# A change to a kernel

A Trainium2 kernel in raw Bass. Each change is traced through the code before it is run; then its result is given, and at the end why.

## The inputs

From the reference program:

~~~python
D_MODEL = 1024
BATCH = 1
SEQ = 512
DEPTH = 2
QBLK = 128
NORM_EPS = 1e-6
ROPE_BASE = 10000.0
MAX_POS_OFFSET = 4096
A_HEADS = 8
A_HEAD_DIM = 64
IDX_HEADS = 4
IDX_DIM = 64
DSA_TOPK = 256
A_WIDTH = A_HEADS * A_HEAD_DIM
B_HEADS = 4
B_QK_DIM = 64
B_V_DIM = 128
RET_CHUNK = 128
B_WIDTH = B_HEADS * B_V_DIM
C_HEADS = 4
C_QK_DIM = 64
C_V_DIM = 128
C_WIDTH = C_HEADS * C_V_DIM
D_HEADS = 8
D_NOPE_DIM = 64
D_ROPE_DIM = 32
D_V_DIM = 64
D_Q_LORA = 256
D_KV_LORA = 128
D_WIDTH = D_HEADS * D_V_DIM
EVEN_MIX_WIDTH = A_WIDTH + B_WIDTH
ODD_MIX_WIDTH = C_WIDTH + D_WIDTH
EVEN_WIDTHS = (A_WIDTH, A_WIDTH, A_WIDTH, A_WIDTH,
               IDX_HEADS * IDX_DIM, IDX_DIM, IDX_HEADS,
               B_HEADS * B_QK_DIM, B_HEADS * B_QK_DIM,
               B_WIDTH, B_WIDTH)
ODD_WIDTHS = (C_HEADS * 2 * C_QK_DIM, C_HEADS * 2 * C_QK_DIM,
              C_WIDTH, C_WIDTH,
              D_Q_LORA, D_KV_LORA, D_ROPE_DIM, D_WIDTH)
EVEN_IN = sum(EVEN_WIDTHS)
DEPTH_2 = 1
def setup_inputs(seed=0):
    out = dict(first_inputs(seed))
    for name, value in second_inputs(seed + 1).items():
        if name != "x":
            out[name + "_2"] = value
    return out
def setup_inputs(seed=0):
    import zlib
    import numpy as np
    out = dict(_drawn_inputs(seed))
    spreads = {}
    factors = {'diff_subln': 24.474,
     'mla_q_norm': 8.0,
     'mla_kv_norm': 8.0,
     'ffn1_norm_2': 4.303,
     'mix_norm_2': 2.78,
     'hgrn_lb_logits_2': 5.255,
     'hgrn_out_norm_2': 6.952,
     'gdn_out_norm_2': 5.898,
     'ffn2_norm_2': 4.919}
    for name, (base, spread) in spreads.items():
        noise = np.random.default_rng([zlib.crc32(name.encode()), seed]).standard_normal(out[name].shape)
        drawn = base * np.exp(spread * noise) if base else spread * noise
        out[name] = __import__('jax').numpy.asarray(drawn.astype(out[name].dtype))
    for name, factor in factors.items():
        out[name] = (out[name] * factor).astype(out[name].dtype)
    return out
~~~

## The kernel

This version passes the check below. Parts that the changes do not touch are left out, as marked.

~~~python
from contextlib import ExitStack
import numpy as np
import concourse.bass as bass
from concourse import mybir
F32 = mybir.dt.float32
I32 = mybir.dt.int32
ALU = mybir.AluOpType
ACT = mybir.ActivationFunctionType
AX = mybir.AxisListType
P = 128
T = 512
NT = T // P
D = 1024
KD = D // P
# ... lines 15 to 26 left out
B_H, B_K, B_V = 4, 64, 128
# ... lines 28 to 47 left out
def constants():
# ... lines 49 to 62 left out
    gam = 1.0 - 2.0 ** (-5.0 - np.arange(B_H))
# ... lines 64 to 145 left out
class Program:
    def __init__(self, nc, ctx, A, out, stages):
# ... lines 148 to 166 left out
        sem = lambda name: ctx.enter_context(nc.semaphore(name))
        self.sem = sem
# ... lines 169 to 197 left out
        self.steps = {"dve": sem("dve_step"), "act": sem("act_step"), }
        self.step_n = {"dve": 0, "act": 0}
# ... lines 200 to 239 left out
        self.softplus_one = sem("softplus_one")
        self.squared = sem("squared")
# ... lines 242 to 250 stand in the diff
        self.lower_ready = sem("lower_ready")
        self.blocks_gathered = sem("blocks_gathered")
# ... lines 253 to 268 left out
        self.met = {}
# ... lines 270 to 282 left out
    def const(self, name, n=None):
        a, b = self.const_at[name]
        return self.consts[:, a:b]
# ... lines 286 to 299 left out
        bank = among[at % len(among)]
# ... lines 301 to 303 left out
    def bank(self, key):
        return self.psum[:, self.jobs[key][0], :]
    def turn(self, key):
        return self.jobs[key][1]
    def full_of(self, key):
        return self.bank_full[self.jobs[key][0]]
    def free_of(self, key):
        return self.bank_free[self.jobs[key][0]]
    def one_more(self, who):
        self.step_n[who] += 1
        return self.steps[who]
# ... lines 315 to 318 left out
        self.met[who] = self.met.get(who, 0) + 1
# ... lines 320 to 323 left out
def pe_transpose(K, pe, key, src, n_cols=P):
    bank = K.next_bank(key)
# ... lines 326 to 330 left out
def pe_token_major(K, pe, key, act, n_cols, k0=0, nk=KD, col=0, blk=None, started=False, tiles=range(NT)):
    slot = K.ring[:, blk % SLOTS]
    for t in tiles:
        bank = K.next_bank((key, t))
# ... lines 335 to 342 left out
def pe_feature_major(K, pe, key, act, cols, blk, started=False):
    slot = K.ring[:, blk % SLOTS]
    for n, c in enumerate(cols):
        bank = K.next_bank((key, n))
# ... lines 347 to 353 left out
def pe_square(K, pe, key, act, after=None):
# ... lines 355 to 358 left out
def pe_square_half(K, pe, key, act, blk, half, k0, nk, after=None):
    slot = K.ring[:, blk % SLOTS]
    for t in range(NT):
        bank = pe_fresh(K, pe, (key, half, t))
# ... lines 363 to 370 left out
    K.banks_in_turn = LOW_BANKS
# ... lines 372 to 375 left out
        bank = pe_fresh(K, pe, (key, 0, t))
# ... lines 377 to 380 left out
    K.banks_in_turn = HIGH_BANKS
# ... lines 382 to 389 left out
    K.banks_in_turn = ALL_BANKS
# ... lines 391 to 394 left out
def pair(ap):
    return ap.rearrange("p (q t) -> p q t", q=2)
def quarters(K, blk, nk, inner=None):
# ... lines 398 to 415 left out
def pe_seven(K, pe, key, blk, nk, act, weights, tokens, token_major, inner=None, late_tokens=False):
# ... lines 417 to 426 left out
        bank = pe_fresh(K, pe, (key, name))
# ... lines 428 to 442 left out
def dve_weight_sums(K, dve, blk, nk, weights, used, inner=None):
# ... lines 444 to 450 left out
    dve.tensor_tensor(w21, w11, w21, ALU.subtract).then_inc(K.one_more("dve"), 1)
    dve.tensor_tensor(s2, s1, w11, ALU.subtract).then_inc(K.one_more("dve"), 1)
    dve.wait_ge(K.steps["dve"], K.step_n["dve"])
    dve.tensor_tensor(s4, w12, s2, ALU.subtract).then_inc(K.weights_summed, 1)
def dve_token_sums(K, dve, act, nk, tokens, used=None, but_last=False):
# ... lines 456 to 460 left out
    dve.tensor_tensor(t1, x12, x11, ALU.subtract).then_inc(K.one_more("dve"), 1)
    dve.wait_ge(K.steps["dve"], K.step_n["dve"])
    dve.tensor_tensor(t2, x22, t1, ALU.subtract).then_inc(K.one_more("dve"), 1)
    if not but_last:
        dve.tensor_tensor(t3, x22, x12, ALU.subtract).then_inc(K.one_more("dve"), 1)
    dve.wait_ge(K.steps["dve"], K.step_n["dve"])
    dve.tensor_tensor(t4, t2, x21, ALU.subtract).then_inc(K.tokens_summed, 1)
def dve_last_token_sum(K, dve, act, nk, tokens, plain):
# ... lines 469 to 471 left out
    dve.tensor_tensor(t3, act[:, n:nk, HIGH], act[:, 0:n, HIGH], ALU.subtract).then_inc(K.tokens_summed, 1)
def dve_product(K, dve, key, name, out, other, op=ALU.add, scale=None, keep=False):
    key = (key, name)
    bank = K.bank(key)
    if len(out.shape) == 3:
        bank = pair(bank)
    dve.wait_ge(K.full_of(key), K.turn(key))
    if scale is None:
        ins = dve.tensor_tensor(out, other, bank, op)
    else:
        ins = dve.scalar_tensor_tensor(out, bank, scale, other, ALU.mult, ALU.add)
# ... lines 483 to 491 left out
def dve_seven_added(K, dve, key, quarter, copied, base, scale, between=None, finish=None):
# ... lines 493 to 515 left out
def dve_seven_fresh(K, dve, key, quarter, base, between=None):
# ... lines 517 to 527 left out
def mean_square(K, t, half=None):
    return K.stat[:, 128 + 2 * t:130 + 2 * t] if half is None else K.stat[:, 128 + 2 * t + half:129 + 2 * t + half]
def pe_next_norm(K, pe, s, same_banks=False):
    def turn(t):
        K.norm_n["pe"] += 1
        pe.wait_ge(K.diagonals, K.norm_n["pe"])
        for half in range(2):
            key = (s, "next", t, half)
            bank = K.next_bank(key, (K.jobs[((s, "out"), half, t)][0],) if same_banks else None)
            if K.turn(key) > 1:
                pe.wait_ge(K.free_of(key), K.turn(key) - 1)
            for c in range(4):
                kt = 4 * half + c
                last = pe.matmul(bank[:, c * P:(c + 1) * P], K.x_res[:, t, kt * P:(kt + 1) * P], K.diag[:, t % 2, :],
                                 start=True, stop=True)
            last.then_inc(K.full_of(key), 1)
    def after(t):
# ... lines 545 to 566 left out
        ins = act.activation(K.h_t[:, c, t * P:(t + 1) * P], K.bank(key)[:, c * P:(c + 1) * P], ACT.Copy,
                             scale=K.gains[:, gain + c:gain + c + 1])
# ... lines 569 to 584 left out
def dve_next_diagonal(K, dve, s, t):
# ... lines 586 to 588 left out
    dve.tensor_scalar(K.diag[:, t % 2, :], K.const("ident"), rate, None, ALU.mult).then_inc(K.diagonals, 1)
# ... lines 590 to 645 left out
def sp_setup_rest(K, sp):
# ... lines 647 to 651 left out
    for name, n in (("diff_subln", 128), ("hgrn_out_norm_2", 128), ("gdn_out_norm_2", 128), ("gdn_a_log_2", 16),
                    ("gdn_dt_bias_2", 16)):
        sp.dma_start(K.small_rows[:, at:at + n], K.A[name][0:1, :].to_broadcast([P, n])).then_inc(K.consts_landed, 16)
        at += n
    lam = K.A["diff_lambda"].rearrange("a b c -> a (b c)")
    sp.dma_start(K.small_rows[:, at:at + 256], lam.to_broadcast([P, 256])).then_inc(K.consts_landed, 16)
CONST_DMAS = 2 + 6
def pe_setup(K, pe, s):
# ... lines 660 to 662 left out
    bank = K.next_bank("gains")
    n = GAIN_COUNT
    pe.transpose(bank[:, 0:n], stage[0:n, 0, :], K.const("ident")[0:n, 0:n]).then_inc(K.full_of("gains"), 1)
    after = pe_next_norm(K, pe, "setup")
# ... lines 667 to 748 left out
        ins = dve.tensor_scalar(red[:, n, :], red[:, n, :], -3.1415925, None, ALU.max)
# ... lines 750 to 770 left out
    V = {}
# ... lines 772 to 783 left out
    V = ffn_views(K)
# ... lines 785 to 807 left out
    V = ffn_views(K)
# ... lines 809 to 821 left out
    before = ((s, FFN_BLOCKS - 1), "p2")
# ... lines 823 to 827 left out
        before = ((s, "out", n), "p2")
# ... lines 829 to 866 left out
    V = ffn_views(K)
# ... lines 868 to 926 left out
def over(ap, n, axis=1):
    shape = list(ap.shape)
    shape.insert(axis, n)
    return ap.unsqueeze(axis).to_broadcast(shape)
def attention_buffers(K, at):
    masked, at = K.carve(at, 2, T)
# ... lines 933 to 935 left out
def pe_attention(K, pe, tag, steps, bufs, beside=None):
# ... lines 937 to 969 left out
def act_attention(K, act, tag, steps, bufs, beside=None):
    masked, probs, probs_t = bufs
# ... lines 972 to 991 left out
def dve_attention(K, dve, tag, steps, bufs, beside=None):
    masked, _, _ = bufs
# ... lines 994 to 1077 left out
    V, e = {}, 0
# ... lines 1079 to 1081 left out
        V[name], e = K.carve(e, *shape)
# ... lines 1083 to 1088 left out
        V[name], e = K.carve(e, *shape)
# ... lines 1090 to 1097 left out
    steps = []
# ... lines 1099 to 1107 left out
EVEN_STREAMS = ("bqk", "bv", "ag", "bg")
# ... lines 1109 to 1113 left out
        bank = K.next_bank(key, HIGH_BANKS)
# ... lines 1115 to 1118 left out
def pe_even(K, pe, s):
    V = even_views(K)
    K.banks_in_turn = LOW_BANKS
# ... lines 1122 to 1124 left out
    bank = pe_fresh(K, pe, (s, "ik"))
# ... lines 1126 to 1132 left out
    bank = pe_fresh(K, pe, (s, "ik2"))
    pe.matmul(bank[64:128, :], K.const("ident")[0:64, 0:64], V["ik_t"][0:64, 0, :], start=True,
              stop=True).then_inc(K.full_of((s, "ik2")), 1)
    bank = pe_fresh(K, pe, (s, "iw"))
# ... lines 1137 to 1158 left out
    K.banks_in_turn = LOW_BANKS
    fill = (None for name in EVEN_STREAMS for _ in pe_stream_token(K, pe, (s, name), K.h_t))
    def beside(m):
        pe_take(fill, 4)
        K.banks_in_turn = SIDE_BANKS
# ... lines 1164 to 1180 left out
        K.banks_in_turn = LOW_BANKS
    pe_attention(K, pe, "a", even_steps(K, V), V["att"], beside)
    K.banks_in_turn = ALL_BANKS
# ... lines 1184 to 1194 left out
    bank = pe_fresh(K, pe, (s, "u", t))
# ... lines 1196 to 1204 left out
        bank = pe_fresh(K, pe, (s, "qk", t, par))
# ... lines 1206 to 1214 left out
        bank = pe_fresh(K, pe, (s, "r", t, par))
# ... lines 1216 to 1224 left out
    V = even_views(K)
# ... lines 1226 to 1296 left out
def dve_even(K, dve, s):
    V = even_views(K)
# ... lines 1299 to 1357 left out
    for t in range(NT):
        for h in range(B_H):
            n = t * B_H + h
            m = V["mixed"][:, t, 512 + h * P:512 + (h + 1) * P]
            dve.tensor_scalar(m, m, K.stat[:, 208 + 2 * n:209 + 2 * n], K.stat[:, 240 + n:241 + n],
                                            ALU.subtract, ALU.mult).then_inc(K.one_more("dve"), 1)
# ... lines 1364 to 1367 left out
        ins = dve.tensor_tensor(m, m, V["bg"][:, t, :], ALU.mult)
# ... lines 1369 to 1379 left out
    ins = dve.tensor_tensor(V["kz"][:, t, :].rearrange("p (h c) -> p h c", h=B_H),
                            k.rearrange("p (h c) -> p h c", h=B_H), over(K.const("zeta"), 64, 2), ALU.mult)
# ... lines 1382 to 1384 left out
    bank = K.bank((s, "u", t))
# ... lines 1386 to 1421 left out
    V, e = {}, 0
# ... lines 1423 to 1426 left out
        V[name], e = K.carve(e, *shape)
# ... lines 1428 to 1432 left out
        V[name], e = K.carve(e, *shape)
# ... lines 1434 to 1446 left out
    steps = []
# ... lines 1448 to 1458 left out
    steps = []
# ... lines 1460 to 1474 left out
def pe_odd(K, pe, s):
    V = odd_views(K)
# ... lines 1477 to 1496 left out
    K.banks_in_turn = LOW_BANKS
    fill = (None for name in ("cg", "dg") for _ in pe_stream_token(K, pe, (s, name), K.h_t))
# ... lines 1499 to 1517 left out
        K.banks_in_turn = SIDE_BANKS
# ... lines 1519 to 1529 left out
        K.banks_in_turn = LOW_BANKS
# ... lines 1531 to 1565 left out
def act_odd(K, act, s):
    V = odd_views(K)
    for t in range(NT):
        key = ((s, "lat"), t)
        act.wait_ge(K.full_of(key), K.turn(key))
        act.copy(V["lat"][:, t, :], K.bank(key)[:, 0:M_QL + M_KL + M_R]).then_inc(K.free_of(key), 1)
# ... lines 1572 to 1578 left out
    for name in ODD_BLOCKS:
        key = ((s, name), "p1")
        act.wait_ge(K.full_of(key), K.turn(key))
        act.copy(odd_quarter(V, name)(0, 0), pair(K.bank(key))).then_inc(K.free_of(key), 1)
# ... lines 1583 to 1595 left out
    def beside_mla(n):
        h = (n + 5) // 4
        if 2 <= h < M_H and n % 4 == 3:
            act.wait_ge(K.full_of((s, "q_t", h)), K.turn((s, "q_t", h)))
            act.copy(V["q_t"][0:M_Q, h % 4, :], K.bank((s, "q_t", h))[0:M_Q, :]).then_inc(K.free_of((s, "q_t", h)), 1)
        h = (n + 4) // 4
        if 2 <= h < M_H and n % 4 == 0:
            act.wait_ge(K.full_of((s, "k_t", h)), K.turn((s, "k_t", h)))
            act.copy(V["k_t"][0:M_Q, h % 4, :], K.bank((s, "k_t", h))[0:M_Q, :]).then_inc(K.free_of((s, "k_t", h)), 1)
# ... lines 1605 to 1629 left out
def act_odd_stream(K, act, s, V, tile):
# ... lines 1631 to 1633 left out
    act.copy(V[name][:, t, :], K.bank(key)).then_inc(K.free_of(key), 1)
# ... lines 1635 to 1638 left out
def act_latents_up(K, act, s, V):
    for t in range(NT):
        for n, (c0, c1) in enumerate(((0, 512), (512, 768))):
            key = (s, "uq", t, n)
            act.wait_ge(K.full_of(key), K.turn(key))
            act.copy(V["qd"][:, t, c0:c1], K.bank(key)[:, 0:c1 - c0]).then_inc(K.free_of(key), 1)
    for t in range(NT):
        for n in range(2):
# ... lines 1647 to 1651 left out
            act.copy(full, bank[:, :, 0:M_N]).then_inc(K.one_more("act"), 1)
            act.copy(values, bank[:, :, M_N:M_N + M_V]).then_inc(K.free_of(key), 1)
def dve_odd(K, dve, s):
    V = odd_views(K)
# ... lines 1656 to 1673 left out
    def beside_diff(n):
# ... lines 1675 to 1682 left out
        if n in range(8, 12):
# ... lines 1684 to 1689 left out
            dve.tensor_copy(full[:, :, M_N:M_Q], rope.to_broadcast([P, M_H, M_R])).then_inc(
# ... lines 1691 to 1736 left out
    V = {}
# ... lines 1738 to 1766 left out
    return V
def gdn_views(K, V):
# ... lines 1769 to 1775 stand in the diff
    for name, shape in (("state_s", (4, P)), ("decayed", (4, P)), ("resid", (4, P)), ("v_new", (4, P)),
                        ("q_state", (4, P)), ("kte", (2 * 4, P))):
        V[name], e = K.carve(e, *shape)
# ... lines 1779 to 1781 left out
        V[name], e = K.carve(e, n)
    V["diag"] = V["diag"].rearrange("p (u c) -> p u c", c=32)
    V["block"], V["block_t"] = (V["bm"][:, 512 * n:512 * n + 512].rearrange("p (u c) -> p u c", c=32) for n in range(2))
# ... lines 1785 to 1790 stand in the diff
    return ap.rearrange("p (n r m) -> p n r m", r=2, m=m)
def pe_mix(K, pe, s):
    V = mix_views(K)
    pe.wait_ge(K.taps_landed, 16)
    bank = pe_fresh(K, pe, (s, "taps"))
    pe.transpose(bank[:, 0:P], K.conv_w[:], K.const("ident")).then_inc(K.full_of((s, "taps")), 1)
# ... lines 1797 to 1802 left out
    for g in range(2):
        blk = K.next_block()
        pe.wait_ge(K.weight_landed[blk % SLOTS], K.landed_at[blk])
        pe_token_major(K, pe, (s, "hi", g), K.h_t, 512, blk=blk, tiles=HGRN_FIRST[g])
        rest = HGRN_REST[g]
        for lv in range(LEVELS + 1):
# ... lines 1809 to 1823 left out
            if lv < len(rest):
# ... lines 1825 to 1828 left out
                pe_token_major(K, pe, (s, name, g), K.h_t, 512, blk=blk, tiles=[t])
        pe.drain().then_inc(K.phase_met, 1)
        if g == 0:
            fill = pe_stream_feature(K, pe, (s, "hq", 1), K.h_t)
        else:
            fill = pe_stream_token(K, pe, (s, "gate_h", 0), K.h_t)
        pe_take(fill, 2 * KD)
        pe.wait_ge(K.phase_met, K.phase_end("pe"))
        pe_hgrn_states(K, pe, s, V, g, fill)
# ... lines 1838 to 1842 left out
        else:
            fill = pe_stream_token(K, pe, (s, "gate_h", 1), K.h_t)
            pe_take(fill, 2 * KD)
# ... lines 1846 to 1862 left out
    K.banks_in_turn = LOW_BANKS
# ... lines 1864 to 1890 left out
        bank = pe_fresh(K, pe, (s, "gab", t))
# ... lines 1892 to 1894 left out
def pe_hgrn_states(K, pe, s, V, g, fill):
    K.banks_in_turn = WORK_BANKS
    pe.wait_ge(K.hgrn_k_to_end, g + 1)
    for h in range(4):
        bank = pe_fresh(K, pe, (s, "ke", g, h))
# ... lines 1900 to 1914 left out
    pe_take(fill, KD)
    pe.wait_ge(K.hgrn_states, g + 1)
    for j in range(NT):
        bank = pe_fresh(K, pe, (s, "ho", g, j))
# ... lines 1919 to 1926 left out
    K.banks_in_turn = ALL_BANKS
# ... lines 1928 to 1932 left out
        bank = K.next_bank((key, n), FILL_BANKS)
# ... lines 1934 to 1947 left out
        bank = K.next_bank((key, t), FILL_BANKS)
# ... lines 1949 to 1957 left out
def pe_take(stream, n):
    for _ in range(n):
        next(stream, None)
def pe_fresh(K, pe, key):
    bank = K.next_bank(key)
    if K.turn(key) > 1:
        pe.wait_ge(K.free_of(key), K.turn(key) - 1)
    return bank
def pe_gdn(K, pe, s, V):
    K.banks_in_turn = SIDE_BANKS
    pe.wait_ge(K.gdn_decays, 1)
    bank = pe_fresh(K, pe, (s, "gam"))
# ... lines 1970 to 1976 stand in the diff
        pe_gdn_prepare(K, pe, s, V, g, fill)
        pe_gdn_inverse_and_state(K, pe, s, V, g, fill)
    pe_take(fill, NT * KD)
# ... lines 1980 to 1982 left out
    K.banks_in_turn = ALL_BANKS
LEAD, FIRST_LEAD = 12, 16
# ... lines 1985 to 1996 left out
def pe_gdn_prepare(K, pe, s, V, g, fill):
    c_qk = V["c_qk"][:, 4 * (g % 2):4 * (g % 2) + 4, :]
    for n in range(4):
# ... lines 2000 to 2010 stand in the diff
            ts = slice(j * P, (j + 1) * P)
# ... lines 2012 to 2014 left out
            last.then_inc(K.full_of((s, "kq", g, j)), 1)
# ... lines 2016 to 2022 stand in the diff
def gdn_squares(V, n):
    return V["sq" if n < 2 else "c_v"][:, n % 2, :]
# ... lines 2025 to 2035 stand in the diff
    pe.wait_ge(K.blocks_solved, 2 * g + 1)
    for p in range(2):
        bank = pe_fresh(K, pe, (s, "x5", g, p))
# ... lines 2039 to 2042 left out
    pe_take(fill, 4)
# ... lines 2044 to 2047 left out
    bank = pe_fresh(K, pe, (s, "t5", g))
# ... lines 2049 to 2051 left out
    for p in range(2):
        a, b = slice(64 * p, 64 * p + 32), slice(64 * p + 32, 64 * p + 64)
        bank = pe_fresh(K, pe, (s, "r5", g, p))
# ... lines 2055 to 2057 left out
    pe_take(fill, 4)
    pe.wait_ge(K.blocks_placed, 6 * g + 2)
    pe.wait_ge(K.free_of((s, "t5", g)), K.turn((s, "t5", g)))
    for p in range(2):
        bank = pe_fresh(K, pe, (s, "x6", g, p))
# ... lines 2063 to 2067 left out
    pe_take(fill, 4)
    pe.wait_ge(K.free_of((s, "r5", g, 1)), K.turn((s, "r5", g, 1)))
    pe.wait_ge(K.blocks_placed, 6 * g + 4)
    for p in range(2):
        pe.wait_ge(K.free_of((s, "x6", g, p)), K.turn((s, "x6", g, p)))
        bank = pe_fresh(K, pe, (s, "r6", g, p))
# ... lines 2074 to 2078 left out
    pe_take(fill, 4)
# ... lines 2080 to 2086 left out
    for j in range(NT):
        n = NT * g + j
        ts = slice(j * P, (j + 1) * P)
        if j:
            pe.wait_ge(K.free_of((s, "su", g, j - 1)), K.turn((s, "su", g, j - 1)))
            bank = pe_fresh(K, pe, (s, "ks", g, j))
# ... lines 2093 to 2102 left out
        bank = pe_fresh(K, pe, (s, "vn", g, j))
# ... lines 2104 to 2121 left out
        pe.wait_ge(K.products_ready, g + 1)
        bank = pe_fresh(K, pe, (s, "do", g, j))
# ... lines 2124 to 2129 left out
def act_mix(K, act, s):
    V = mix_views(K)
    act.wait_ge(K.full_of((s, "taps")), K.turn((s, "taps")))
    act.copy(K.conv_w[:], K.bank((s, "taps"))[:, 0:P]).then_inc(K.free_of((s, "taps")), 1)
    act.wait_ge(K.lb_shifted, 1)
    act.activation(V["lb"][:, 2:4, :], V["lb"][:, 0:2, :], ACT.Exp).then_inc(K.lb_exps, 1)
    for g in range(2):
# ... lines 2137 to 2143 left out
        if g == 0:
# ... lines 2145 to 2149 left out
            act.copy(K.stat[:, 72:73], K.stat[:, 73:74]).then_inc(K.hgrn_queries, 1)
# ... lines 2151 to 2153 left out
        for lv in range(LEVELS + 2):
            if lv < LEVELS:
                act.wait_ge(K.hgrn_diffs, g * LEVELS + lv + 1)
                w = V["w"][:, lv % 2, :]
                act.activation(w, w, ACT.Exp).then_inc(K.hgrn_decays, 1)
            for t in HGRN_TILES_AFTER[lv]:
                if t < NT:
                    act.wait_ge(K.full_of(((s, "hi", g), t)), K.turn(((s, "hi", g), t)))
                    act.copy(V["v"][:, t, :], K.bank(((s, "hi", g), t))).then_inc(K.free_of(((s, "hi", g), t)), 1)
# ... lines 2163 to 2169 left out
        act.activation(V["w"][:, 0, :], V["b"].rearrange("p h t -> p (h t)"), ACT.Exp).then_inc(K.one_more("act"), 1)
        act.activation(V["b_end"][:, 0, :], V["b"].rearrange("p h (c i) -> p (h c) i", i=CH)[:, :, CH - 1],
                                     ACT.Exp).then_inc(K.one_more("act"), 1)
        act.wait_ge(K.steps["act"], K.step_n["act"])
        act.activation(V["w"][:, 1, :], V["w"][:, 1, :], ACT.Exp).then_inc(K.hgrn_end_decays, 1)
        for h in range(4):
            act.wait_ge(K.full_of((s, "ke", g, h)), K.turn((s, "ke", g, h)))
            act.copy(V["k"][:, h, :], K.bank((s, "ke", g, h))).then_inc(K.free_of((s, "ke", g, h)), 1)
        if g == 0:
            act.wait_ge(K.hgrn_queries_used, 1)
            for h in range(4):
                act.wait_ge(K.full_of(((s, "hq", 1), h)), K.turn(((s, "hq", 1), h)))
                act.copy(V["q"][:, h, :], K.bank(((s, "hq", 1), h))).then_inc(K.free_of(((s, "hq", 1), h)), 1)
# ... lines 2183 to 2198 left out
    for kt in range(KD):
        act.wait_ge(K.full_of((s, "o_t", kt)), K.turn((s, "o_t", kt)))
        act.copy(V["o_t"][:, kt, :], K.bank((s, "o_t", kt))).then_inc(K.free_of((s, "o_t", kt)), 1)
        act.wait_ge(K.free_of((s, "o_t", kt)), K.turn((s, "o_t", kt)))
    act_gate(K, act, V["gate_y"], (s, "gate_h", 1), 1, (2, 3))
    for half in range(2):
        key = ((s, "y_h", half), "p1")
        act.wait_ge(K.full_of(key), K.turn(key))
        act.copy(V["y"][:, 0:2, half * BANK:half * BANK + HALF], pair(K.bank(key))).then_inc(K.free_of(key), 1)
        for t in range(NT) if half == 0 else ():
            key = (s, "gab", t)
            act.wait_ge(K.full_of(key), K.turn(key))
            act.copy(V["gd_raw"][:, t, :], K.bank(key)[:, 0:32]).then_inc(K.free_of(key), 1)
    act.drain().then_inc(K.phase_met, 1)
    act.wait_ge(K.phase_met, K.phase_end("act"))
    raw, gd = V["gd_raw"], V["gd"]
    act.wait_ge(K.softplus_in, 1)
    act.activation(gd[:, 2, :].rearrange("p (t v) -> p t v", t=NT), raw[:, :, 16:32], ACT.Sigmoid).then_inc(K.one_more("act"), 1)
    act.activation(gd[:, 3, :], gd[:, 1, :], ACT.Abs).then_inc(K.one_more("act"), 1)
    act.wait_ge(K.steps["act"], K.step_n["act"])
    act.activation(gd[:, 3, :], gd[:, 3, :], ACT.Exp, scale=-1.0).then_inc(K.one_more("act"), 1)
    act.activation(V["sc16"], K.small_rows[:, 384:400], ACT.Exp).then_inc(K.softplus_exp, 1)
    act.wait_ge(K.softplus_one, 1)
    act.activation(gd[:, 3, :], gd[:, 3, :], ACT.Ln).then_inc(K.softplus_ln, 1)
    act_gdn(K, act, s, V)
    for n in range(4):
        key = ((s, "y_g", n), "p1")
        act.wait_ge(K.full_of(key), K.turn(key))
        if n < 2:
            act.copy(V["y2"][:, 0:2, n * BANK:n * BANK + HALF], pair(K.bank(key))).then_inc(K.free_of(key), 1)
        else:
# ... lines 2230 to 2232 left out
            act.copy(V["copied2"], K.bank(key)).then_inc(K.free_of(key), 1)
    for kt in range(KD):
# ... lines 2235 to 2237 left out
        act.copy(K.h_t[:, kt, :], K.bank((s, "y_t", kt))).then_inc(K.free_of((s, "y_t", kt)), 1)
# ... lines 2239 to 2241 left out
def act_gate(K, act, dst, key, half, tiles=range(NT)):
    for t in tiles:
        act.wait_ge(K.full_of((key, t)), K.turn((key, t)))
        act.activation(dst[:, t, half * 512:(half + 1) * 512], K.bank((key, t)), ACT.Sigmoid).then_inc(K.free_of((key, t)), 1)
# ... lines 2246 to 2251 stand in the diff
            act_gdn_pad(K, act, s, V, 0, n)
        if n:
# ... lines 2254 to 2271 left out
def act_gdn_pad(K, act, s, V, g, n):
# ... lines 2273 to 2277 left out
    act.copy(V["pad"][:, n % 2, 3:T + 3], K.bank(key)).then_inc(K.one_more("act"), 1)
# ... lines 2279 to 2302 left out
def act_gdn_outputs(K, act, s, V, g):
# ... lines 2304 to 2306 left out
    for n in range(4):
        dst = V["og_s"][:, n, :] if g < 3 else V["og_t"][:, 12 + n, :]
        act.wait_ge(K.full_of((s, "og_t", g, n)), K.turn((s, "og_t", g, n)))
# ... lines 2310 to 2319 stand in the diff
        key = (s, "sums", g, n)
        act.wait_ge(K.full_of(key), K.turn(key))
        act.activation(gdn_squares(V, n), K.bank(key), ACT.Ln, bias=K.eps[:, 0:1]).then_inc(K.free_of(key), 1)
    for n in range(4):
        key = (s, "sums", g, n)
        act.wait_ge(K.free_of(key), K.turn(key))
        act.activation(gdn_squares(V, n), gdn_squares(V, n), ACT.Exp, scale=-0.5).then_inc(K.inverse_norms, 1)
    if g:
        act_gdn_outputs(K, act, s, V, g - 1)
    act_gdn_decay(K, act, s, V, g, 0)
# ... lines 2330 to 2340 stand in the diff
    act_gdn_pad(K, act, s, V, g, 7)
# ... lines 2342 to 2347 left out
def act_gdn_values(K, act, s, V, g, n):
    act.wait_ge(K.full_of((s, "v_tok", g, n)), K.turn((s, "v_tok", g, n)))
    src = K.bank((s, "v_tok", g, n)).rearrange("p (t c) -> p t c", t=NT)
    act.copy(V["v_tok"][:, :, n * P:(n + 1) * P], src).then_inc(K.free_of((s, "v_tok", g, n)), 1)
def act_gdn_inverse_and_state(K, act, s, V, g):
    key = (s, "x5", g, 0)
    act.wait_ge(K.full_of(key), K.turn(key))
    act.copy(V["x5"][32:64].rearrange("p u c -> p (u c)"), K.bank(key)[32:64, :]).then_inc(K.free_of(key), 1)
# ... lines 2356 to 2366 left out
    act.copy(V["x6"][64:128, 0:8, :].rearrange("p u c -> p (u c)"), K.bank(key)[64:128, :]).then_inc(K.free_of(key), 1)
# ... lines 2368 to 2377 left out
    for j in range(NT):
        col = j * 16 + 4 * g
        if j:
# ... lines 2381 to 2384 left out
            for v in range(4):
                ins = act.activation(V["q_state"][:, v, :], K.bank(key)[:, v * P:(v + 1) * P], ACT.Copy,
                                     scale=V["gd"][:, 4, col + v:col + v + 1])
# ... lines 2388 to 2391 left out
        act.copy(V["v_new"].rearrange("p v t -> p (v t)"), K.bank(key)).then_inc(K.free_of(key), 1)
# ... lines 2393 to 2406 left out
def act_gdn_keys_to_end(K, act, s, V, g, j):
    if g or j >= 2:
        before = (g, j - 2) if j >= 2 else (g - 1, j + 2 if j == 0 else 1)
# ... lines 2410 to 2413 left out
    col = j * 16 + 4 * g
    for v in range(4):
        ins = act.activation(V["kte"][:, 4 * (j % 2) + v, :], V["k_tok"][:, j, (v // 2) * P:(v // 2 + 1) * P], ACT.Copy,
                             scale=V["gd"][:, 6, col + v:col + v + 1])
# ... lines 2418 to 2428 left out
def dve_mix(K, dve, s):
    V = mix_views(K)
# ... lines 2431 to 2433 left out
    dve.tensor_tensor(lb[:, 0, :], K.gains[:, l0:l0 + 8], lb[:, 4, :], ALU.subtract).then_inc(K.one_more("dve"), 1)
    dve.wait_ge(K.steps["dve"], K.step_n["dve"])
    dve.tensor_tensor(lb[:, 1, :], K.gains[:, l0 + 8:l0 + 16], lb[:, 4, :], ALU.subtract).then_inc(K.lb_shifted, 1)
# ... lines 2437 to 2444 left out
    for g in range(2):
# ... lines 2446 to 2464 left out
        def diffs(lv):
# ... lines 2466 to 2468 left out
            dve.tensor_tensor(wh[:, :, 1, :], bh[:, :, 1, :], ref, ALU.subtract).then_inc(K.one_more("dve"), 1)
            dve.wait_ge(K.steps["dve"], K.step_n["dve"])
            dve.tensor_tensor(wh[:, :, 0, :], ref, bh[:, :, 0, :], ALU.subtract).then_inc(K.hgrn_diffs, 1)
        def scores(lv):
            for h in range(4):
# ... lines 2474 to 2478 left out
                if lv == 0:
                    dve.tensor_tensor(dst, bank, over(mask, NT), ALU.mult).then_inc(K.free_of(key), 1)
                else:
                    dve.copy_predicated(dst, over(mask.bitcast(I32), NT), bank).then_inc(K.free_of(key), 1)
# ... lines 2483 to 2503 left out
        dve.tensor_tensor(V["w"][:, 1, :].rearrange("p (c i) -> p c i", i=CH),
                                 ends[:, :, CH - 1:CH].to_broadcast([P, 4 * NC, CH]), ends, ALU.subtract).then_inc(K.hgrn_to_end, 1)
# ... lines 2506 to 2551 left out
    raw, gd = V["gd_raw"], V["gd"]
    g4 = lambda i: gd[:, i, :].rearrange("p (t v) -> p t v", t=NT)
    dve.tensor_tensor(g4(1), raw[:, :, 0:16], over(K.small_rows[:, 400:416], NT), ALU.add).then_inc(K.softplus_in, 1)
    dve.wait_ge(K.softplus_exp, 1)
    dve.tensor_scalar(gd[:, 3, :], gd[:, 3, :], 1.0, None, ALU.add).then_inc(K.softplus_one, 1)
    dve.wait_ge(K.softplus_ln, 1)
    dve.scalar_tensor_tensor(gd[:, 3, :], gd[:, 1, :], 0.0, gd[:, 3, :], ALU.max, ALU.add).then_inc(K.one_more("dve"), 1)
    dve.wait_ge(K.steps["dve"], K.step_n["dve"])
    dve.tensor_tensor(g4(3), g4(3), over(V["sc16"], NT), ALU.mult).then_inc(K.one_more("dve"), 1)
    dve.wait_ge(K.steps["dve"], K.step_n["dve"])
    dve.tensor_scalar(gd[:, 0, :], gd[:, 3, :], -1.0, None, ALU.mult).then_inc(K.gdn_decays, 1)
# ... lines 2563 to 2596 left out
def dve_head_norm(K, dve, o, col, gain, gate, squares, n_squares, done):
# ... lines 2598 to 2600 left out
    for t in range(NT):
        for h in range(4):
            n = t * 4 + h
            x = o[:, t, col + h * P:col + (h + 1) * P]
# ... lines 2605 to 2607 left out
    for t in range(NT):
        x = o[:, t, col:col + 512]
        ins = dve.tensor_tensor(x, x, gate[:, t, :], ALU.mult)
# ... lines 2611 to 2615 left out
def dve_gdn(K, dve, s, V):
    gd = V["gd"]
    dve.memset(V["pad"][:, :, 0:3], 0.0).then_inc(K.delta_entered, 1)
    dve.wait_ge(K.free_of((s, "gam")), K.turn((s, "gam")))
    dve.tensor_scalar(gd[:, 7, :], gd[:, 4, :], -1.0, None, ALU.mult).then_inc(K.one_more("dve"), 1)
    dve.tensor_tensor(gd[:, 6, :], gd[:, 6, :], gd[:, 2, :], ALU.mult).then_inc(K.one_more("dve"), 1)
# ... lines 2622 to 2628 left out
def dve_gdn_conv(K, dve, s, V, g, n):
    key = ((s, "gqk", g), n) if n < 4 else ((s, "gv", g), n - 4)
    dve.wait_ge(K.free_of(key), K.turn(key))
    acc, x = V["acc"][:, n % 2, :], V["pad"][:, n % 2, :]
    for i in range(2):
# ... lines 2634 to 2648 stand in the diff
    dve.wait_ge(K.steps["dve"], K.step_n["dve"])
    for t in range(NT):
# ... lines 2651 to 2655 left out
def dve_gdn_products(K, dve, s, V, g, j):
    col = j * 16 + 4 * g
# ... lines 2658 to 2664 stand in the diff
    dve.tensor_tensor(V["masked"][:, j % 2, :].rearrange("p (m w) -> p m w", m=2),
                      K.bank(key).rearrange("p (m w) -> p m w", m=2), over(K.const("pair"), 2), ALU.mult).then_inc(K.free_of(key), 1)
    dve.wait_ge(K.steps["dve"], K.step_n["dve"])
    dve.wait_ge(K.free_of(key), K.turn(key))
    two = lambda w: masked[:, :, w, :].unsqueeze(2).to_broadcast([P, 2, 2, P])
    by_head = lambda ap: ap.rearrange("p (m r) t -> p m r t", r=2)
    if j == 0 and g:
        dve.wait_ge(K.full_of((s, "og_t", g - 1, 3)), K.turn((s, "og_t", g - 1, 3)))
# ... lines 2673 to 2682 stand in the diff
        c = V["c_qk"][:, 4 * (g % 2) + n, :]
# ... lines 2684 to 2693 stand in the diff
    dve.wait_ge(K.blocks_gathered, 16 * (g + 1))
    units = V["diag"].rearrange("p u c -> p c u").unsqueeze(2).to_broadcast([P, 32, 2, 4 * NT])
# ... lines 2696 to 2698 left out
    for j in range(31):
        rows, cols = 31 - j, min(j + 1, 16)
        column = bm[:, 32 * j + j + 1:32 * j + 32].unsqueeze(2).to_broadcast([P, rows, cols])
        row = over(bt[:, 16 * j:16 * j + cols], rows)
        outer = V["bx"][:, 0:rows * cols].rearrange("p (i c) -> p i c", c=cols)
# ... lines 2704 to 2706 left out
        dve.tensor_tensor(rest, rest, outer, ALU.subtract).then_inc(K.one_more("dve"), 1)
# ... lines 2708 to 2711 left out
def dve_gdn_inverse_and_state(K, dve, s, V, g):
# ... lines 2713 to 2729 left out
    for j in range(NT):
        col = j * 16 + 4 * g
        if j:
            key = (s, "ks", g, j)
            dve.wait_ge(K.full_of(key), K.turn(key))
            for v in range(4):
                ins = dve.scalar_tensor_tensor(V["resid"][:, v, :], K.bank(key)[:, v * P:(v + 1) * P],
                                               V["gd"][:, 7, col + v:col + v + 1], V["v_tok"][:, j, v * P:(v + 1) * P],
                                               ALU.mult, ALU.add)
                ins.then_inc(K.free_of(key) if v == 3 else K.residual_ready, 1)
            if j < NT - 1:
                ends = V["gd"][:, 5, col:col + 4].unsqueeze(2).to_broadcast([P, 4, P])
# ... lines 2742 to 2745 left out
        elif g < 3:
# ... lines 2747 to 2760 left out
def dve_gdn_output(K, dve, s, V, g, j):
# ... lines 2762 to 2764 left out
    if j:
        dve.wait_ge(K.free_of((s, "qs", g, j)), K.turn((s, "qs", g, j)))
# ... lines 2767 to 2778 stand in the diff
        pool.memset(V["bt"], 0.0).then_inc(K.identity_set, 1)
        pool.wait_ge(K.identity_set, 3 * g + 1)
        for h in range(2):
            ones = K.halves[:, h:h + 1].to_broadcast([P, 16])
            pool.tensor_copy(V["bt"][:, 256 * h:256 * (h + 1):17], ones).then_inc(K.identity_set, 1)
        pool.wait_ge(K.identity_set, 3 * (g + 1))
        for j in range(NT):
            pool.wait_ge(K.lower_ready, NT * g + j + 1)
# ... lines 2787 to 2792 stand in the diff
            pool.tensor_copy(V["tt"][rows, :, rows], V["block"][rows]).then_inc(K.blocks_placed, 1)
        pool.wait_ge(K.blocks_solved, 2 * g + 2)
        for b in (2, 3, 0, 1):
            rows = slice(32 * b, 32 * b + 32)
            pool.tensor_copy(V["rr"][rows, :, rows], V["block_t"][rows]).then_inc(K.blocks_placed, 1)
# ... lines 2798 to 2810 left out
ROW_OF = {"even": ("post_norm", 0), "odd": ("post_norm", 1)}
def build(nc, A, out, stages=STAGES):
    with ExitStack() as ctx:
        K = Program(nc, ctx, A, out, stages)
        K.eps = ctx.enter_context(nc.sbuf_tensor("eps", [P, 1], F32))
        K.trig = ctx.enter_context(nc.sbuf_tensor("trig", [P, 2, NT * 48], F32))
        K.gd_raw = ctx.enter_context(nc.sbuf_tensor("delta_raw", [P, NT, 32], F32))
        K.halves = ctx.enter_context(nc.sbuf_tensor("block_halves", [P, 2], F32))
# ... lines 2819 to 2824 stand in the diff
        K.diag = K.stat[:, 256:512].rearrange("p (n t) -> p n t", n=2)
        K.norm_n = {"pe": 0}
        K.added = {"act": 0, "shifts": 0}
        K.outs_n = 0
        K.squared_n = 0
        K.following = {s: (stages[n + 1] if n + 1 < len(stages) else None) for n, s in enumerate(stages)}
        K.rows_landed = 0
        K.rows_used = 0
        K.att_base, base = {}, 0
# ... lines 2834 to 2854 left out
        def _(sp):
            sp_setup(K, sp)
            for i, blk in enumerate(K.blocks):
# ... lines 2858 to 2862 left out
                for at, src in blk:
                    if at == "uq":
                        dst = slot[:, 0:3, :].rearrange("p a b -> p (a b)").rearrange("p (k c) -> p k c", k=2)
                    elif at == "ukv":
# ... lines 2867 to 2872 left out
        def _(pool):
            rows = [ROW_OF[s] for s in stages if s in ROW_OF] + [("final_norm_2", None)]
            for n, (name, i) in enumerate(rows):
                if n == len(rows) - 1 and "mix" in stages:
# ... lines 2877 to 2889 left out
                pool.dma_start(K.row[:], src.to_broadcast([P, D])).then_inc(K.row_landed, 16)
# ... lines 2891 to 2908 left out
~~~

## The check

Each version is built for the chip and then run in the instruction-level simulator with its race detector on. The run must end, and the outputs must be finite and agree with the reference within bounds. A version can fail by a data race, a semaphore race, a deadlock, NaN or inf, wrong values, a read of memory that it has not written, or a refusal by the build. The simulator fills memory that was never written with NaN and refuses most reads of bytes that still belong to an earlier tile.

## Change 1, to the kernel above

~~~diff
--- before.py
+++ after.py
@@ -242,9 +242,13 @@
         self.sums_read = sem("sums_read")
         self.inverse_norms = sem("inverse_norms")
         self.unit_vectors = sem("unit_vectors")
-        self.cum_scaled = sem("cum_scaled")
+        self.rates_summed = sem("rates_summed")
+        self.rate_rows_copied = sem("rate_rows_copied")
+        self.rate_rows_stored = sem("rate_rows_stored")
+        self.rate_rows_landed = sem("rate_rows_landed")
+        self.rates_subtracted = sem("rates_subtracted")
+        self.decays_ready = sem("decays_ready")
         self.decays_beta = sem("decays_beta")
-        self.decays_used = sem("decays_used")
         self.products_ready = sem("products_ready")
         self.identity_set = sem("identity_set")
         self.inputs_landed = sem("inputs_landed")
@@ -1769,7 +1773,7 @@
     e = 0
     for name, shape in (("c_qk", (2 * 4, T)), ("v_tok", (NT, 512)), ("k_tok", (NT, 256)), ("lower", (4 * NT, P)),
                         ("rr", (4 * NT, P)), ("tt", (4 * NT, 64)), ("qk", (4 * NT, P)), ("decay", (2, 512)),
-                        ("masked", (2, 512)), ("cums", (2, 512)), ("z", (NT, 512)), ("pad", (2, T + 3)),
+                        ("masked", (2, 512)), ("rates", (2, 512)), ("z", (NT, 512)), ("pad", (2, T + 3)),
                         ("acc", (2, T)), ("c_v", (2, T)), ("sq", (2, T)), ("og_s", (4, T)), ("gd", (8, 64))):
         V[name], e = K.carve(e, *shape)
     serial = e
@@ -1785,6 +1789,7 @@
     V["o_tok"], _ = K.carve(4096 + 2048 + 1024, NT, 512)
     V["x5"], e = K.carve(4096 + 2048 + 1024 + 2048 + 2048 + 1024 + 2048, 4 * NT, 32)
     V["x6"], e = K.carve(e, 4 * NT, 64)
+    V["rate_rows"] = V["masked"][0:64, 1, 0:P]
     V["sc16"] = K.sc16[:]
     V["gd_raw"] = K.gd_raw[:]
 def halves(ap, m):
@@ -1970,7 +1975,8 @@
     K.banks_in_turn = WORK_BANKS
     pe.matmul(bank[:, 0:64], K.const("cum"), V["gd"][:, 0, :], start=True, stop=True)
     pe.matmul(bank[:, 64:128], K.const("ones"), V["gd"][:, 0, :], start=True, stop=True)
-    pe.matmul(bank[:, 128:192], K.const("after"), V["gd"][:, 0, :], start=True, stop=True).then_inc(K.full_of((s, "gam")), 1)
+    pe.matmul(bank[:, 128:192], K.const("after"), V["gd"][:, 0, :], start=True, stop=True)
+    pe.matmul(bank[0:64, 192:320], V["gd"][:, 0, :], K.const("cum"), start=True, stop=True).then_inc(K.full_of((s, "gam")), 1)
     fill = pe_gdn_stream(K, pe, s)
     pe_take(fill, FIRST_LEAD)
     for g in range(4):
@@ -2000,11 +2006,10 @@
         pe.wait_ge(K.squared, 4 * g + n + 1)
         bank = pe_fresh(K, pe, (s, "sums", g, n))
         pe.matmul(bank, K.const("ones"), gdn_squares(V, n), start=True, stop=True).then_inc(K.full_of((s, "sums", g, n)), 1)
-    pe_take(fill, 6 if g else 8)
+    pe_take(fill, 8)
     if g:
         pe_gdn_outputs(K, pe, s, V, g - 1)
     for pair in ((0, 1), (2, 3)):
-        pe_gdn_decays(K, pe, s, V, g, pair)
         pe.wait_ge(K.unit_vectors, 4 * g + 4)
         for j in pair:
             bank = pe_fresh(K, pe, (s, "kq", g, j))
@@ -2016,7 +2021,7 @@
         pe_take(fill, 4)
     for m in range(2):
         pe_transpose(K, pe, (s, "k_tok", g, m), lambda t, m=m: c_qk[:, 2 + m, t * P:(t + 1) * P])
-    pe_take(fill, 4 * KD - (LEAD if g else FIRST_LEAD) - (14 if g else 16))
+    pe_take(fill, 4 * KD - (LEAD if g else FIRST_LEAD) - 16)
     for n in range(2):
         pe_gdn_values(K, pe, s, V, g, n)
     pe_take(fill, 4 * KD)
@@ -2025,11 +2030,6 @@
 def pe_gdn_values(K, pe, s, V, g, n):
     pe.wait_ge(K.conv_silu, 8 * g + 5 + n)
     pe_transpose(K, pe, (s, "v_tok", g, n), lambda t: V["c_v"][:, n % 2, t * P:(t + 1) * P])
-def pe_gdn_decays(K, pe, s, V, g, tiles):
-    for j in tiles:
-        pe.wait_ge(K.cum_scaled, NT * g + j + 1)
-        bank = pe_fresh(K, pe, (s, "diff", g, j))
-        pe.matmul(bank, K.const("after"), V["cums"][:, j % 2, :], start=True, stop=True).then_inc(K.full_of((s, "diff", g, j)), 1)
 def pe_gdn_inverse_and_state(K, pe, s, V, g, fill):
     lower, rr, tt, x5, x6 = V["lower"], V["rr"], V["tt"], V["x5"], V["x6"]
     units = range(4 * NT)
@@ -2246,6 +2246,8 @@
 def act_gdn(K, act, s, V):
     bank = K.bank((s, "gam"))
     act.wait_ge(K.full_of((s, "gam")), K.turn((s, "gam")))
+    act.copy(V["gd"][:, 1, :], bank[:, 0:64]).then_inc(K.rates_summed, 1)
+    act.copy(V["rate_rows"], bank[0:64, 192:320]).then_inc(K.rate_rows_copied, 1)
     act.activation(V["gd"][:, 4:7, :].rearrange("p a b -> p (a b)"), bank[:, 0:192], ACT.Exp).then_inc(K.free_of((s, "gam")), 1)
     for n in range(5):
         if n < 4:
@@ -2310,10 +2312,11 @@
         act.activation(dst, K.bank((s, "og_t", g, n)), ACT.Copy,
                        scale=K.gains[:, gain:gain + 1]).then_inc(K.free_of((s, "og_t", g, n)), 1)
 def act_gdn_decay(K, act, s, V, g, j):
-    act.wait_ge(K.full_of((s, "diff", g, j)), K.turn((s, "diff", g, j)))
-    if j >= 2:
-        act.wait_ge(K.decays_used, 3 * g + j - 1)
-    act.activation(V["decay"][:, j % 2, :], K.bank((s, "diff", g, j)), ACT.Exp).then_inc(K.free_of((s, "diff", g, j)), 1)
+    decay = V["decay"][:, j % 2, :]
+    act.wait_ge(K.rates_subtracted, NT * g + j + 1)
+    act.activation(decay, decay, ACT.Relu, scale=-1.0).then_inc(K.one_more("act"), 1)
+    act.wait_ge(K.steps["act"], K.step_n["act"])
+    act.activation(decay, decay, ACT.Exp, scale=-1.0).then_inc(K.decays_ready, 1)
 def act_gdn_prepare(K, act, s, V, g):
     act_gdn_pad(K, act, s, V, g, 4)
     for n in range(4):
@@ -2330,11 +2333,11 @@
     act_gdn_decay(K, act, s, V, g, 1)
     act_gdn_pad(K, act, s, V, g, 5)
     act_gdn_decay(K, act, s, V, g, 2)
-    act_gdn_decay(K, act, s, V, g, 3)
     for m in range(2):
         act.wait_ge(K.full_of((s, "k_tok", g, m)), K.turn((s, "k_tok", g, m)))
         src = K.bank((s, "k_tok", g, m)).rearrange("p (t c) -> p t c", t=NT)
         act.copy(V["k_tok"][:, :, m * P:(m + 1) * P], src).then_inc(K.free_of((s, "k_tok", g, m)), 1)
+    act_gdn_decay(K, act, s, V, g, 3)
     act_gdn_conv_silu(K, act, s, V, g, 4)
     act_gdn_pad(K, act, s, V, g, 6)
     act_gdn_conv_silu(K, act, s, V, g, 5)
@@ -2634,15 +2637,14 @@
         dve.scalar_tensor_tensor(acc, x[:, i:T + i], conv_tap(K, g, n, i), acc, ALU.mult, ALU.add).then_inc(K.one_more("dve"), 1)
         dve.wait_ge(K.steps["dve"], K.step_n["dve"])
     dve.scalar_tensor_tensor(acc, x[:, 2:T + 2], conv_tap(K, g, n, 2), acc, ALU.mult, ALU.add).then_inc(K.conv_done, 1)
-def dve_gdn_cums(K, dve, s, V, g, j):
-    if j >= 2:
-        dve.wait_ge(K.full_of((s, "diff", g, j - 2)), K.turn((s, "diff", g, j - 2)))
-    elif g:
-        dve.wait_ge(K.full_of((s, "diff", g - 1, j + 2)), K.turn((s, "diff", g - 1, j + 2)))
+def dve_gdn_rates(K, dve, s, V, g, j):
+    n = NT * g + j
+    dve.wait_ge(K.rates_summed, 1)
+    dve.wait_ge(K.rate_rows_landed, 16 * (n + 1))
     col = j * 16 + 4 * g
-    rates = V["gd"][:, 0, col:col + 4].unsqueeze(2).to_broadcast([P, 4, P])
-    dve.tensor_tensor(V["cums"][:, j % 2, :].rearrange("p (v t) -> p v t", v=4), over(K.const("cum"), 4), rates,
-                      ALU.mult).then_inc(K.cum_scaled, 1)
+    own = V["gd"][:, 1, col:col + 4].unsqueeze(2).to_broadcast([P, 4, P])
+    rows, decay = (V[name][:, j % 2, :].rearrange("p (v t) -> p v t", v=4) for name in ("rates", "decay"))
+    dve.tensor_tensor(decay, rows, own, ALU.subtract).then_inc(K.rates_subtracted, 1)
 def dve_gdn_outputs(K, dve, s, V, g):
     dve.wait_ge(K.output_deviations, g + 1)
     dve.reciprocal(K.stat[:, 112:128], K.stat[:, 96:112]).then_inc(K.one_more("dve"), 1)
@@ -2658,7 +2660,7 @@
     beta = V["gd"][:, 2, col:col + 4].unsqueeze(2).to_broadcast([P, 4, P])
     decay = V["decay"][:, j % 2, :].rearrange("p (v t) -> p v t", v=4)
     masked = V["masked"][:, j % 2, :].rearrange("p (m w t) -> p m w t", m=2, w=2)
-    dve.wait_ge(K.free_of((s, "diff", g, j)), K.turn((s, "diff", g, j)))
+    dve.wait_ge(K.decays_ready, NT * g + j + 1)
     dve.tensor_tensor(decay, decay, beta, ALU.mult).then_inc(K.one_more("dve"), 1)
     key = (s, "kq", g, j)
     dve.wait_ge(K.full_of(key), K.turn(key))
@@ -2673,10 +2675,10 @@
     ins = dve.tensor_tensor(by_head(V["lower"][:, 4 * j:4 * j + 4, :]), two(0), by_head(decay), ALU.mult)
     ins.then_inc(K.lower_ready, 1)
     ins = dve.tensor_tensor(by_head(V["qk"][:, 4 * j:4 * j + 4, :]), two(1), by_head(decay), ALU.mult)
-    ins.then_inc(K.products_ready if j == NT - 1 else K.decays_used, 1)
+    ins.then_inc(K.products_ready if j == NT - 1 else K.one_more("dve"), 1)
 def dve_gdn_prepare(K, dve, s, V, g):
-    dve_gdn_cums(K, dve, s, V, g, 0)
-    dve_gdn_cums(K, dve, s, V, g, 1)
+    dve_gdn_rates(K, dve, s, V, g, 0)
+    dve_gdn_rates(K, dve, s, V, g, 1)
     if g:
         dve_gdn_outputs(K, dve, s, V, g - 1)
     for n in range(4):
@@ -2684,10 +2686,10 @@
         scale = DK ** -0.5 if n < 2 else 1.0
         dve.wait_ge(K.inverse_norms, 4 * g + n + 1)
         dve.scalar_tensor_tensor(c, gdn_squares(V, n), scale, c, ALU.mult, ALU.mult).then_inc(K.unit_vectors, 1)
-    dve_gdn_cums(K, dve, s, V, g, 2)
-    dve_gdn_cums(K, dve, s, V, g, 3)
     for j in range(NT):
         dve_gdn_products(K, dve, s, V, g, j)
+        if j + 2 < NT:
+            dve_gdn_rates(K, dve, s, V, g, j + 2)
     dve_gdn_conv(K, dve, s, V, g, 4)
     dve_gdn_conv(K, dve, s, V, g, 5)
     bm, bt = V["bm"], V["bt"]
@@ -2767,12 +2769,24 @@
         dve.tensor_tensor(o, V["q_state"].rearrange("p v t -> p (v t)"), K.bank(key), ALU.add).then_inc(K.free_of(key), 1)
     else:
         dve.tensor_copy(o, K.bank(key)).then_inc(K.free_of(key), 1)
+def pool_gdn_rates(K, pool, V, g, tiles):
+    for j in tiles:
+        n = NT * g + j
+        if n >= 2:
+            pool.wait_ge(K.rates_subtracted, n - 1)
+        rows = K.rates_dram[16 * j + 4 * g:16 * j + 4 * g + 4, :].rearrange("(a v) t -> a (v t)", a=1)
+        pool.dma_start(V["rates"][:, j % 2, :], rows.to_broadcast([P, 512])).then_inc(K.rate_rows_landed, 16)
 def pool_gdn(K, pool, V):
     pool.wait_ge(K.delta_entered, 1)
     pool.memset(V["rr"], 0.0).then_inc(K.triangles_zeroed, 1)
     pool.memset(V["tt"], 0.0).then_inc(K.triangles_zeroed, 1)
     pool.wait_ge(K.triangles_zeroed, 2)
+    pool.wait_ge(K.rate_rows_copied, 1)
+    pool.dma_start(K.rates_dram, V["rate_rows"]).then_inc(K.rate_rows_stored, 16)
+    pool.wait_ge(K.rate_rows_stored, 16)
+    pool_gdn_rates(K, pool, V, 0, (0, 1))
     for g in range(4):
+        pool_gdn_rates(K, pool, V, g, (2, 3))
         if g:
             pool.wait_ge(K.free_of(("mix", "og_t", g - 1, 3)), K.turn(("mix", "og_t", g - 1, 3)))
             pool.dma_start(K.og_dram[:, 4 * (g - 1):4 * g, :], V["og_s"]).then_inc(K.outputs_spilled, 16)
@@ -2787,6 +2801,8 @@
             for b in range(4):
                 rows, units = slice(32 * b, 32 * b + 32), slice(4 * j, 4 * j + 4)
                 pool.tensor_copy(V["diag"][rows, units, :], V["lower"][rows, units, rows]).then_inc(K.blocks_gathered, 1)
+        if g < 3:
+            pool_gdn_rates(K, pool, V, g + 1, (0, 1))
         pool.wait_ge(K.blocks_solved, 2 * g + 1)
         for b in range(2):
             rows = slice(32 * b, 32 * b + 32)
@@ -2819,6 +2835,7 @@
         K.sc16 = ctx.enter_context(nc.sbuf_tensor("delta_rates", [P, 16], F32))
         K.y_dram = nc.dram_tensor("y_spill", [P, NT, D], F32).ap() if "mix" in stages else None
         if "mix" in stages:
+            K.rates_dram = nc.dram_tensor("rate_rows", [64, P], F32).ap()
             K.og_dram = nc.dram_tensor("outputs_spill", [P, 2 * KD, T], F32).ap()
         K.y_spilled, K.y_reloaded = K.sem("y_spilled"), K.sem("y_reloaded")
         K.lam = ctx.enter_context(nc.sbuf_tensor("lam", [P, 8], F32))
~~~

### Trace

1. Hunks in order.
- Semaphores: `cum_scaled` and `decays_used` go. `rates_summed`, `rate_rows_copied`, `rate_rows_stored`, `rate_rows_landed`, `rates_subtracted` and `decays_ready` come.
- `gdn_views`: `cums` is renamed `rates`, same shape (2, 512). `rate_rows` aliases `masked[0:64, 1, 0:P]`.
- `pe_gdn`: a fourth matmul into the `gam` bank, `bank[0:64, 192:320]`.
- `pe_gdn_prepare`: `pe_gdn_decays` and its four `diff` banks go; the fill counts change.
- `act_gdn`: two copies out of `gam`, into `gd` row 1 and `rate_rows`.
- `act_gdn_decay`: Relu then Exp in place; tile 3 moves behind the `k_tok` copies.
- DVE: `dve_gdn_rates` subtracts; the products wait on `decays_ready`; rates for j+2 follow products j.
- Pool: one DMA store to `rates_dram`, then sixteen broadcast loads.
- `build`: `rates_dram` [64, 128].

2. Is the arithmetic the same? The old value was `after`.T @ (`cum` * rate), which is the sum of rates over i < s <= t, and zero for t < i. The new fourth matmul gives row v, column t = sum of `gd[s,0,v]*cum[s,t]`, the running sum G[t]. `gd` row 1 holds G[i] from `bank[:, 0:64]`. `decay` = G[t] - G[i]; Relu with scale -1 gives max(G[i]-G[t], 0), and Exp with scale -1 gives exp(min(G[t]-G[i], 0)). The rates are negative (`gd[:, 3, :], -1.0`), so for t >= i this is the old value and for t < i it is 1, as before. Row index `16*j + 4*g` matches column `j*16 + 4*g`. The values agree.

3. Is the new matmul legal? Stationary [128, 64] and moving [128, 128] give output [64, 128], columns 192 to 319 of a 512-column bank. Each matmul has `start=True` and none accumulates, so clearing bits does no harm. The increment on the last matmul covers the earlier three, since the Trainium skill's TensorE page says matmuls complete in program order. ACT's two copies precede its Exp, whose increment frees the bank.

4. Who else uses `gd` row 1? DVE reads it in the softplus step, before `then_inc(K.gdn_decays, 1)`. PE waits on that, and ACT waits for the `gam` bank. The overwrite is ordered, and DVE's later read has `wait_ge(K.rates_summed, 1)`.

5. Is `rate_rows` safe in `masked` slot 1? ACT writes it, and Pool waits `rate_rows_copied` 1 before the store. The loads follow `rate_rows_stored` 16, a lone DMA on that semaphore. Products j = 1 overwrite the slot only after DVE's `rate_rows_landed` waits, hence after the store. ACT's write also follows its `phase_met` wait. What occupied these bytes earlier, and any DMA on them, is left out.

6. Does `decay` collide with `x5` and `x6`? In elements `decay` starts at 4096+2048+1024+2048+2048+1024+2048 = 14336 and ends at 15360. `x5` is 14336 to 14848, `x6` 14848 to 15872. So DVE's early write for group g+1 lands on group g's `x5` and `x6`. DVE first passes `inverse_and_state` for g, where `wait_ge(K.full_of(key), ...)` on `ks` for j = 1..3 lies behind PE's `x5`/`x6` matmuls in PE order. Those reads are done.

7. Do the in-place steps order? DVE subtract increments `rates_subtracted`; ACT waits NT*g+j+1, runs Relu, waits its own step, runs Exp, increments `decays_ready`; DVE waits the same count. Rates j+2 reuse the `decay` slot after products j, whose reads were issued earlier on DVE's FIFO queue. The changed `one_more("dve")` is evaluated only in its branch, so the step count stays true.

8. Is there a cycle? ACT tile 2 needs rates 2, behind products 0, which need tile 0 and `kq` 0. ACT tile 3 now stands after the `k_tok` copies, so PE must reach the `k_tok` transposes without products 3. That holds with at least three banks in `WORK_BANKS`; its size is left out. Pool at g waits `rates_subtracted` 4g+1 and 4g+2, met by DVE's first two calls in prepare g, whose loads were issued in g-1. For g+1, tile 0 waits 4g+3, met by rates 2 of g. No cycle appears. Fill totals: 16+8+4+4+0 = 32 at g = 0 and 12+8+4+4+4 = 32 later.

9. Are the loads matched to their waits? Pool runs `pool_gdn_rates(K, pool, V, 0, (0, 1))`. For n = 0 and n = 1 the condition `if n >= 2` is false, so two DMAs start back to back, both with `then_inc(K.rate_rows_landed, 16)`. DVE waits `16 * (n + 1)` = 16 for n = 0. What makes the 16 come from n = 0? Nothing in the code: Pool does not wait for the first load before issuing the second.

10. The Trainium skill's DMA page says a Pool DMA's 16 is the sum of 16 engines that finish independently, and that a wait for 16(k+1) on a semaphore shared by two DMAs in flight can pass before DMA k has landed. It also says two DMAs through one engine have no write order. So n = 1's increments can fill the wait for n = 0, and DVE can then read `rates[:, 0, :]` unlanded.

11. A middle trip: n = 2 is issued once `rates_subtracted` reaches 1, that is after subtract 0, while n = 1 may still be in flight. DVE's wait for 32 can be met by n = 0 plus part of n = 1 and n = 2. At g+1, n = 4 and n = 5 have only `rates_subtracted` 3 and 4 between them, not landings of each other. The last pair, 14 and 15, is alike. By contrast the weights use `weight_landed[blk % SLOTS]`, a semaphore per slot.

12. Weighing. Values, aliasing and the `gam` bank hold. The one open fault is `rate_rows_landed`: intermediate waits on one semaphore with two loads in flight. It is met at the first `dve_gdn_rates`, as a wait which different increments can meet, before any stale read would matter. The forecast is a semaphore race; the doubt is whether the detector counts DMAs of one Pool queue as ordered.

Verdict before the run: it fails with a semaphore race (chance of passing: 33 in 100).

### Result

The version failed with a semaphore race.

~~~text
SemaphoreRace: DVE (I-13568) waits for semaphore $195 rate_rows_landed >= 16, which can be met by Pool (I-15806) (incremented it to 16) and also by Pool (I-15807) (incremented it to 32): on hardware the wait may pass after either.
~~~

## Trying a fix

Steps 9 and 10 found it: DVE I-13568 is the wait for n = 0, `rate_rows_landed` >= 16. Pool I-15806 and I-15807 are loads 0 and 1, bringing 16 and 32. Step 11's later pairs share the slip. Each `rates` slot needs its own semaphore and count.

~~~diff
--- before.py
+++ after.py
@@ -246,5 +246,5 @@
         self.rate_rows_copied = sem("rate_rows_copied")
         self.rate_rows_stored = sem("rate_rows_stored")
-        self.rate_rows_landed = sem("rate_rows_landed")
+        self.rate_rows_landed = [sem("rate_rows_landed_%d" % n) for n in range(2)]
         self.rates_subtracted = sem("rates_subtracted")
         self.decays_ready = sem("decays_ready")
@@ -2641,5 +2641,5 @@
     n = NT * g + j
     dve.wait_ge(K.rates_summed, 1)
-    dve.wait_ge(K.rate_rows_landed, 16 * (n + 1))
+    dve.wait_ge(K.rate_rows_landed[n % 2], 16 * (n // 2 + 1))
     col = j * 16 + 4 * g
     own = V["gd"][:, 1, col:col + 4].unsqueeze(2).to_broadcast([P, 4, P])
@@ -2776,5 +2776,5 @@
             pool.wait_ge(K.rates_subtracted, n - 1)
         rows = K.rates_dram[16 * j + 4 * g:16 * j + 4 * g + 4, :].rearrange("(a v) t -> a (v t)", a=1)
-        pool.dma_start(V["rates"][:, j % 2, :], rows.to_broadcast([P, 512])).then_inc(K.rate_rows_landed, 16)
+        pool.dma_start(V["rates"][:, j % 2, :], rows.to_broadcast([P, 512])).then_inc(K.rate_rows_landed[n % 2], 16)
 def pool_gdn(K, pool, V):
     pool.wait_ge(K.delta_entered, 1)
~~~

Load n+2 is issued only after subtract n, which follows the wait for load n, so each slot's semaphore has one load in flight. Since NT is 4, n % 2 equals j % 2, and each semaphore counts to 128 over eight loads. One more semaphore is taken. The doubt left is a fault that this race hid, such as earlier use of the `rate_rows` bytes or the left-out size of `WORK_BANKS`. Chance of passing: 80 in 100.

The patched version failed with a data race.

~~~text
RaceCondition: Single-core race (core 0)
WRITE(arena) without proper synchronization with prior op READ(arena) which is DVE instruction #1511, but this WRITE is only synchronized with DVE instructions through #1509.
Prior Instruction I-13587 : DVE TensorTensor out=[dt.float32@arena_set+12288:[[29824, 128], [1, 512]]] in=[dt.float32@arena_set+15488:[[29824, 128], [256, 2], [0, 2], [1, 128]], dt.float32@arena_set+14336:[[29824, 128], [1, 512]]] op=AluOpType.mult  update:S[dve_step]++1
Current Instruction I-13590 : DVE TensorTensor wait:S[rate_rows_landed_0]>=32 out=[dt.float32@arena_set+14336:[[29824, 128], [1, 512]]] in=[dt.float32@arena_set+16384:[[29824, 128], [1, 512]], dt.float32@arena_set+25702:[[29824, 128], [1, 4], [0, 128]]] op=AluOpType.subtract  update:S[rates_subtracted]++1
~~~

### A second try, on top of the first

The first fault is gone: the message's `rate_rows_landed_0` >= 32 is rates 2 of group 0 on its own semaphore. A race it hid now shows. DVE #1511 (I-13587), the `qk` multiply of products 0, reads `decay` at 14336; I-13590, the subtract of rates 2, writes the same 512 elements. DVE is known finished only through #1509. Step 7 relied on the FIFO queue, which the detector does not count. The change made DVE write `decay`; before, ACT wrote it and waited on `decays_used`. The subtract must wait for that multiply, whose increment is now `one_more("dve")`. A wait for `K.step_n["dve"]` in `dve_gdn_rates` supplies it, for rates 3 after products 1 too. Products 3 end in `products_ready`, but the later step waits of the solve cover them before the next group.

~~~diff
--- before.py
+++ after.py
@@ -2645,4 +2645,5 @@
     own = V["gd"][:, 1, col:col + 4].unsqueeze(2).to_broadcast([P, 4, P])
     rows, decay = (V[name][:, j % 2, :].rearrange("p (v t) -> p v t", v=4) for name in ("rates", "decay"))
+    dve.wait_ge(K.steps["dve"], K.step_n["dve"])
     dve.tensor_tensor(decay, rows, own, ALU.subtract).then_inc(K.rates_subtracted, 1)
 def dve_gdn_outputs(K, dve, s, V, g):
~~~

Every step counted in `K.step_n["dve"]` was issued earlier on DVE, so the wait cannot deadlock, and it names the last reader of the `decay` slot when j is 2 or 3. The `lower` multiply precedes that reader on DVE. For j = 0 and 1 of a later group, PE's `ks` results also stand between. What remains is a fault further on that this one hid, such as `x5` or `x6` reuse or a bank wait. Chance of passing: 82 in 100.

The patched version passed the check.

The run confirms the two patches together; the patched version was not run on a chip. They cure both faults, and the broadcast loads and both slots stay. The wait before the subtract also stands for j = 0 and 1, where no reader of `decay` is shown to need it.

"The change made DVE write `decay`" is false: `dve.tensor_tensor(decay, decay, beta, ALU.mult)` did already. For products 3, the solve's waits were guessed; the convolution's is printed.

## Why change 1 failed

For a wait for at least a count on a semaphore that is raised by equal increments, an increment that the wait does not count must be ordered after the wait or after the increments that it counts. Load 1's increment was ordered after neither, and the Trainium skill's DMA page supplies the hardware reason. Before the change no load fed this buffer: DVE computed `cums` itself.

On a chip the shared count could fill from the later load's early engine completions, and DVE could read `rates[:, 0, :]` before it has landed. This kernel on a chip: not run.

The second rule: a DVE write must be ordered after the completion of the last read of the bytes, and in this check issue order on DVE is not completion. Before the change, ACT made the first write of each tile's `decay`, and from tile 2 on it waited on `decays_used`, which the last reader raised. The change removed that wait and gave the first write to DVE with none in its place.

The trace in hindsight. The forecast was right for the right cause. Steps 9 and 10 decided it, and they hold. A second fault stood behind it.

Recounted: step 11's waits of 1, 3 and 4, step 8's fills of 32, and step 6's offsets 14336, 14848, 15360 and 15872 hold.

Step 7 closed the reuse of `decay` on "whose reads were issued earlier on DVE's FIFO queue". That is issue order, not completion, and with the first fault mended the check refused exactly that reuse. So step 12's "The one open fault is `rate_rows_landed`" was false too.

Step 5 left the bytes' earlier users open, and step 8 assumed the size of `WORK_BANKS`; the patched version passed with both as they were. Step 12's doubt about DMAs of one Pool queue is settled: the checker does not count them as ordered for this wait.

To carry over. When a change adds DMA loads that share one counting semaphore, check for each intermediate wait whether the next load can be issued before the earlier one has landed; if so, the count does not identify the load, even on one queue. When a change moves a buffer's first write to another engine, find the wait that ordered the old write after the last read, and put one in its place.
